# A change to a kernel

A Trainium2 kernel in raw Bass. Each change is traced through the code before it is run; then its result is given, and at the end why.

## The inputs

From the reference program:

~~~python
D_MODEL = 1024
BATCH = 1
SEQ = 256
DEPTH = 2
GRID_W = 64
CTX_LEN = 256
N_MIXERS = 2
EXPAND = 2
D_INNER = EXPAND * D_MODEL
HG_HEAD_DIM = 128
HG_HEADS = D_INNER // HG_HEAD_DIM
HG_CHUNK = 32
N_HG_LAYERS = (DEPTH + 1) // 2
MLA_NOPE_DIM = 128
MLA_ROPE_DIM = 64
MLA_V_DIM = 128
MLA_HEADS = D_INNER // MLA_V_DIM
MLA_Q_RANK = D_MODEL // 4
MLA_KV_RANK = D_MODEL // 8
MLA_SCALE = (MLA_NOPE_DIM + MLA_ROPE_DIM) ** -0.5
N_MLA_LAYERS = DEPTH // 2
ROPE_THETA = 10000.0
ROPE_AXIS_DIM = MLA_ROPE_DIM // 2
Q_BLOCK = 128
NORM_EPS = 1e-6
N_Q_HEADS = 8
N_KV_HEADS = 2
HEAD_DIM = 64
Q_PER_KV = N_Q_HEADS // N_KV_HEADS
ATTN_WIDTH = N_Q_HEADS * HEAD_DIM
KV_WIDTH = N_KV_HEADS * HEAD_DIM
WINDOW = 128
BLOCK = 128
ROPE_BASE = 10000.0
POOL_GROUPS = 4
POOL_GROUP_DIM = 64
POOL_WIDTH = POOL_GROUPS * POOL_GROUP_DIM
POOL_WINDOWS = (2, 4, 8, 16)
FOURIER_GROUPS = 4
FOURIER_GROUP_DIM = 64
FOURIER_WIDTH = FOURIER_GROUPS * FOURIER_GROUP_DIM
N_BRANCHES = 3
D_FF = 2816
def setup_inputs(seed=0):
    out = dict(first_inputs(seed))
    for name, value in second_inputs(seed + 1).items():
        if name != "x":
            out[name + "_2"] = value
    return out
def setup_inputs(seed=0):
    import zlib
    import numpy as np
    out = dict(_drawn_inputs(seed))
    spreads = {}
    factors = {'mla_qa_norm': 2.774,
     'ctx_2': 4.292,
     'norm_mix_2': 8.0,
     'norm_ffn_2': 8.0,
     'attn_sink_2': 8.0,
     'pool_scale_2': 8.0}
    for name, (base, spread) in spreads.items():
        noise = np.random.default_rng([zlib.crc32(name.encode()), seed]).standard_normal(out[name].shape)
        drawn = base * np.exp(spread * noise) if base else spread * noise
        out[name] = __import__('jax').numpy.asarray(drawn.astype(out[name].dtype))
    for name, factor in factors.items():
        out[name] = (out[name] * factor).astype(out[name].dtype)
    return out
~~~

## The kernel

This version passes the check below. Parts that the changes do not touch are left out, as marked.

~~~python
import concourse.bass as bass
from concourse import mybir
from contextlib import ExitStack, contextmanager
import numpy as np
D = 1024
KT = D // 128
CTX = 256
LAT = 256
T = CTX + LAT
NG = T // 128
EPS = 1e-6
HG_HEADS = 16
# ... lines 13 to 33 left out
class Steps:
    def __init__(self, eng, sem):
        self.eng, self.sem, self.n = eng, sem, 0
# ... lines 37 to 41 left out
    def link(self, ins):
        self.mark(ins)
        self.settle()
# ... lines 45 to 56 left out
class Ring:
# ... lines 58 to 62 left out
    def stage(self, name, slots, words, turns, parts, first_slot=0, at=0, total=None, turned=0, order=None):
# ... lines 64 to 66 left out
        for j in range(slots):
            lo, hi = at + j * words, at + (j + 1) * words
# ... lines 69 to 86 left out
    def fill(self, sp, name, copies, between=None):
# ... lines 88 to 117 left out
def build(nc, w, const, out):
    F32, I32 = mybir.dt.float32, mybir.dt.int32
    ALU, ACT, AX = mybir.AluOpType, mybir.ActivationFunctionType, mybir.AxisListType.X
    V, S, PE = nc.vector, nc.scalar, nc.tensor
    ctx = ExitStack()
    with ctx:
        def sb(name, words, dt=F32):
            return ctx.enter_context(nc.sbuf_tensor(name, [128, words], dt))[:, :]
        def sem(name):
            return ctx.enter_context(nc.semaphore(name))
        ps = ctx.enter_context(nc.psum_tensor("ps", [128, 8, 512], F32))[:, :, :]
# ... lines 129 to 131 left out
        xT = sb("xT", KT * T).rearrange("p (k t) -> p k t", k=KT)
        T_hg = xT.rearrange("p k t -> p (k t)").rearrange("p (s k t) -> p s k t", s=4, k=4)
        x_apart = nc.dram_tensor("x_apart", (128, KT * T), F32, kind="Internal").ap()
        hT = sb("hT", KT * T).rearrange("p (k t) -> p k t", k=KT)
        ring_mem = sb("ring_mem", Ring.WORDS)
        ident = sb("ident", 128)
        ones = sb("ones1024", 128)
        VEC = 520
        vecs = sb("vecs", VEC)
        COND, PRE, POST, MIX, FFN, FINAL, OG, QAG, KVG, PSC, ADAB, MODB, CONV = (
# ... lines 142 to 148 left out
        rstd = sb("rstd", T)
        root = sb("root", T)
# ... lines 151 to 161 left out
        at = Place()
# ... lines 163 to 165 left out
        at = Place()
# ... lines 167 to 187 left out
        at = Place()
# ... lines 189 to 206 left out
        at = Place()
# ... lines 208 to 230 left out
        poolm = at(2 * 4 * 256).rearrange("p (s g t) -> p s g t", s=2, g=4)
# ... lines 232 to 242 left out
        P1_mg = root
        up_free = pooled_at
        ctx2_in = view(pooled, (D, 2), (1, D))
        at = Place()
# ... lines 247 to 252 left out
        at = Place(up_free)
        S_up = at(2 * 4 * 512).rearrange("p (b s k n) -> p b s k n", b=2, s=4, k=4)
        T_up = at(3 * 4 * 256).rearrange("p (s k t) -> p s k t", s=3, k=4)
        U_up = at(3 * 256).rearrange("p (s t) -> p s t", s=3)
        P1_up = root
# ... lines 258 to 263 stand in the diff
        x_loaded, ctx2_loaded, vec_loaded, tab_loaded, msk_loaded = sem("x_loaded"), sem("ctx2_loaded"), sem("vec_loaded"), sem("tab_loaded"), sem("msk_loaded")
        dve_step, act_step, pool_step = sem("dve_step"), sem("act_step"), sem("pool_step")
        vec_turned, vec_ready, x_turned, x_copied = sem("vec_turned"), sem("vec_ready"), sem("x_turned"), sem("x_copied")
        rows_kept, mod_turned, coef_ready = sem("rows_kept"), sem("mod_turned"), sem("coef_ready")
# ... lines 268 to 273 left out
        squared, stat_summed, root_ready, normed, h_ready = (
            sem("squared"), sem("stat_summed"), sem("root_ready"), sem("normed"), sem("h_ready"))
# ... lines 276 to 282 left out
        y_kept, x_added, half_full = sem("y_kept"), sem("x_added"), sem("half_full")
# ... lines 284 to 302 left out
            sem("one_full"), sem("two_full"), sem("five_full"), sem("six_full"), sem("seven_full"))
        one_kept, two_kept, five_kept, seven_kept = sem("one_kept"), sem("two_kept"), sem("five_kept"), sem("seven_kept")
        s3_ready, s2_ready, s4_ready, t_ready, u_ready, whole_ready = (
# ... lines 306 to 311 stand in the diff
        ring.stage("hg_in", 5, 2048, PAIRS, [1] * 5)
        ring.stage("hg_out", 4, 2048, 2, [1] * 4)
        ring.stage("mla_a", 2, 2048, 1, [1, 2], first_slot=4, at=8192)
# ... lines 315 to 317 left out
        for l in range(2):
            ring.stage(f"in{l}", 5, 2048, 1, [1, 4, 4, 1, 1])
            ring.stage(f"merge{l}", 4, 2048, 4, [1, 1, 1, 4])
            ring.stage(f"out{l}", 4, 2048, 1, [1] * 4)
            ring.stage(f"up{l}", 4, 2048, 6, [2] * 4, first_slot=2, at=4096, total=FT, turned=2)
# ... lines 323 to 333 stand in the diff
            if name == "out":
# ... lines 335 to 344 stand in the diff
        def halves(l):
            n = T - CTX * l
            return [("_a", 0, n // 2), ("_b", n // 2, n)]
        h_base = {name: 8 * sum(p for _, p in HNORMS[:n]) for n, (name, _) in enumerate(HNORMS)}
        h_end = {name: h_base[name] + 8 * p for name, p in HNORMS}
        def norm_scalar(act, name, src, sq, n, between=lambda: None, at=0):
            k_n = dict(NORMS)[name]
            for k in range(k_n):
                S.activation(sq(k), src(k), ACT.Square).then_inc(squared, 1)
            between()
            if name in QUARTERED:
                act.wait_ge(quarters_summed, QUARTERED.index(name) + 1)
                act.wait_ge(normed, sq_base[name])
                S.activation(root[:, at:at + n], stat(name, n), ACT.Copy).then_inc(quarters_kept, 1)
            act.wait_ge(stat_summed, norm_no[name] + 1)
            if norm_no[name]:
                act.wait_ge(normed, sq_base[name])
            S.activation(root[:, at:at + n], stat(name, n), ACT.Sqrt, bias=eps, scale=32.0 if name in QUARTERED else 8.0 / k_n).then_inc(root_ready, 1)
        def quarters_tensor(pe, name, sq, n):
            pe.wait_ge(root_ready, norm_no[name])
            for k in range(8):
                pe.wait_ge(squared, sq_base[name] + k + 1)
                c = k % 4 * 32
                mm = PE.matmul(stat(name, n)[c:c + 32, :], ones[:, 0:32], sq(k), start=k < 4, stop=k >= 4)
            mm.then_inc(quarters_summed, 1)
        def whole_tensor(pe, name, n, at=0):
            pe.wait_ge(quarters_kept, QUARTERED.index(name) + 1)
            PE.matmul(stat(name, n), ones, root[:, at:at + n], start=True, stop=True).then_inc(stat_summed, 1)
        def norm_tensor(pe, name, sq, ones_, n):
            k_n = dict(NORMS)[name]
            if norm_no[name]:
                pe.wait_ge(root_ready, norm_no[name])
            for k in range(k_n):
                pe.wait_ge(squared, sq_base[name] + k + 1)
                mm = PE.matmul(stat(name, n), ones_, sq(k), start=k == 0, stop=k == k_n - 1)
            mm.then_inc(stat_summed, 1)
        def norm_vector(dve, st, name, n, at=0):
            dve.wait_ge(root_ready, norm_no[name] + 1)
            st.link(V.reciprocal(rstd[:, at:at + n], root[:, at:at + n]))
        def modulate_coef(st, scale, gain):
            V.scalar_tensor_tensor(coef, scale, 1.0, view(gain, (1, 8), (0, 2)), ALU.add, ALU.mult).then_inc(coef_ready, 1)
        def normed_vector(name, src, c0, c1, at=0):
            for k in range(8):
                V.tensor_tensor(hT[:, k, c0:c1], src(k), rstd[:, at:at + c1 - c0], ALU.mult).then_inc(normed, 1)
# ... lines 389 to 415 left out
        def mod_keep_scalar(act, number, bank, full, count):
# ... lines 417 to 419 left out
            S.activation(mod_rows, bank[:, 0:256], ACT.Copy).then_inc(rows_kept, 1)
# ... lines 421 to 425 left out
        def mod_add_vector(dve, number, bank, dst, group, bias):
            dve.wait_ge(mod_turned, number + 1)
            V.tensor_tensor(view(dst, (4, 4), (2, 2), (1, 2), at=group * 16), view(bank, (32, 4), (128, 2), (1, 2), at=256),
                            view(vecs, (2, 4), (1, 2), (0, 2), at=group * 8 + bias), ALU.add).then_inc(mod_ready, 1)
# ... lines 430 to 437 left out
        def modulate_scalar(act, name, shift, halves):
            act.wait_ge(coef_ready, coef_no[name] + 1)
            for k in range(8):
                act.wait_ge(normed, sq_base[name] + k + 1)
                for c in halves:
                    cols = slice(c * 256, c * 256 + 256)
                    S.activation(hT[:, k, cols], hT[:, k, cols], ACT.Identity, scale=coef[:, k, c:c + 1],
                                 bias=shift[:, k, c:c + 1]).then_inc(h_ready, 1)
        def modulate_part_scalar(act, name, part, shift, cols, c):
            act.wait_ge(coef_ready, coef_no[name] + 1)
            for k in range(8):
                act.wait_ge(normed, sq_base[name + part] + k + 1)
                S.activation(hT[:, k, cols], hT[:, k, cols], ACT.Identity, scale=coef[:, k, c:c + 1],
                             bias=shift[:, k, c:c + 1]).then_inc(h_ready, 1)
# ... lines 452 to 463 left out
        eps = sb("eps", 1)
# ... lines 465 to 480 left out
        def _(sp):
# ... lines 482 to 494 left out
            def mod_load(i, h):
                name, l, group = mod_tiles(i, h // 2)
                k0 = h % 2 * 4
                sp.dma_start(mod_mem, wk[name][l][:, k0:k0 + 4, bass.ds(group * MOD_COLS, MOD_COLS)]).then_inc(mod_loaded, 16)
# ... lines 499 to 503 left out
            sp.wait_ge(x_copied, KT)
            sp.dma_start(x_apart, xT.rearrange("p k t -> p (k t)")).then_inc(x_saved, 16)
# ... lines 506 to 530 left out
            sp.dma_start(xT.rearrange("p k t -> p (k t)"), x_apart).then_inc(x_back, 16)
# ... lines 532 to 553 left out
            def late_load(n):
# ... lines 555 to 558 left out
                elif n >= 3:
# ... lines 560 to 566 left out
            for l in range(2):
# ... lines 568 to 575 left out
                def merge(j, t):
                    if j < 3:
                        return [(strip(f"merge{l}", j, 8), wk["w_in_2"][l][:, :, bass.ds(t * 256 + (1280 + MG_ORDER[j] * 1024), 256)])]
                    s = strip(f"merge{l}", 3, 8)
                    cols = bass.ds(t * 256, 256)
# ... lines 581 to 584 left out
                ring.fill(sp, f"out{l}", lambda j, t: [(strip(f"out{l}", j, 8), wk["w_out_2"][l][:, :, j * 256:j * 256 + 256])])
                ring.fill(sp, f"up{l}", lambda j, f: [
                    (strip(f"up{l}", j, 8)[:, :, 0:128], wk["w_up_2"][l][:, :, f * 128:f * 128 + 128]),
# ... lines 588 to 593 stand in the diff
                sp.dma_start(out[0][g * 128:g * 128 + 128, :], o_out[:, g, :]).then_inc(out_stored, 16)
            sp.wait_ge(out_stored, 32)
        def wait_h(pe, name, k):
            pe.wait_ge(h_ready, h_base[name] + dict(HNORMS)[name] * (k + 1))
# ... lines 598 to 602 left out
        def ada_group_tensor(pe, t):
            for j in range(4):
# ... lines 605 to 616 left out
                elif j == 1:
# ... lines 618 to 1318 left out
                        ffn_norm_tensor(pe, l, "_a")
        def ffn_norm_tensor(pe, l, part):
            _, lo, hi = halves(l)["_a_b".index(part) // 2]
            pe.wait_ge(x_added, x_part(l, "out", part, 1 if part == "_a" else 7))
# ... lines 1323 to 1330 left out
        def up_tensor(pe, l):
# ... lines 1332 to 1339 left out
            def plain(f, between=lambda: None):
# ... lines 1341 to 1345 left out
                product(f, "P1", wj[:, 0:4, 0:128], hT[:, 0:4, a], (lambda k: wait_h(pe, f"ffn{l}_a", k)) if f == 0 else None)
                between()
                product(f, "P2", wj[:, 4:8, 0:128], hT[:, 4:8, a], (lambda k: wait_h(pe, f"ffn{l}_a", 4 + k)) if f == 0 else None)
            def third(f):
                pe.wait_ge(sums_ready, FT * l + f + 1)
                return product(f, "P3", S_up[:, f % 2, 3], hT[:, 4:8, b], (lambda k: wait_h(pe, f"ffn{l}_b", 4 + k)) if f == 0 else None)
# ... lines 1352 to 1378 left out
            ffn_norm_tensor(pe, l, "_b")
            for f in range(FT):
                if f == 0:
                    plain(1, lambda: whole_tensor(pe, f"ffn{l}_b", hw, at=hw))
                    pe.wait_ge(root_ready, norm_no[f"ffn{l}_b"] + 1)
# ... lines 1384 to 1388 left out
        def late_sum_tensor(pe, n):
# ... lines 1390 to 1393 left out
            if n >= 4:
                pe.wait_ge(x_added, x_part(0, "down", "_a", 3 if n == 4 else 7))
# ... lines 1396 to 1404 left out
        def down_tensor(pe, l):
            n = T - CTX * l
            name = f"down{l}"
            late_sums = {(0, 2, 0): 0, (0, 3, 6): 1, ("_a", 0, 6): 2, ("_a", 1, 20): 3, ("_a", 3, 12): 4, ("_b", 3, 4): 5} if l == 0 else {}
            late_turns = {(0, 2, 9): 0, (0, 3, 14): 1, ("_a", 0, 16): 2, ("_a", 2, 6): 3, ("_a", 3, 20): 4} if l == 0 else {}
# ... lines 1410 to 1426 left out
            for part, lo, hi in halves(l):
                for j in range(4):
                    ring.wait_loaded(pe, name, j, 1)
                    if part == "_b":
                        pe.wait_ge(x_added, x_part(l, "down", "_a", j))
                    if l == 0 and j == 3:
                        pe.wait_ge(mod_ready, LATE_FIRST + (4 if part == "_a" else 5))
# ... lines 1434 to 1441 stand in the diff
                        mm.then_inc(out_full, 1)
                        continue
                    strip_used(mm)
                    if j == 0:
                        pe.wait_ge(x_added, x_part(l, "down", "_a", 4))
# ... lines 1447 to 1461 stand in the diff
            pe.wait_ge(tab_loaded, 16)
            pe.wait_ge(x_loaded, 32)
            for k in range(KT):
                if k >= 4:
                    pe.wait_ge(x_copied, k - 3)
                for g in range(NG):
                    mm = PE.transpose(ps[:, k % 4, g * 128:g * 128 + 128], x_in[:, g, k * 128:k * 128 + 128], ident)
# ... lines 1469 to 1471 left out
            for n, rows in enumerate(VROWS):
                bank, col = (6, at_) if n < 5 else (4, 0)
                mm = PE.transpose(ps[:, bank, col:col + rows], v_in[n][0:rows, :], ident[0:rows, 0:rows])
                at_ += rows
            mm.then_inc(vec_turned, 1)
            norm_tensor(pe, "hg_pre", lambda k: hT[:, k, :], ones, T)
# ... lines 1478 to 1481 left out
            pe.wait_ge(x_copied, KT)
# ... lines 1483 to 1517 left out
            for idx, count in enumerate((4, 4, 4, 4, 4, 4, 4, 3, 6, EARLY)):
# ... lines 1519 to 1527 left out
            for l in range(2):
                n, c0 = T - CTX * l, CTX * l
                in_tensor(pe, l)
                attend_tensor(pe, l, lambda: spectra_tensor(pe, l))
                branches_tensor(pe, l)
                merge_tensor(pe, l)
# ... lines 1534 to 1541 stand in the diff
            m = idx % 2
            first_turn = isinstance(i, int) and i == 0
            if idx < 4:
# ... lines 1545 to 1549 left out
                S.activation(k_st[:, d, m * T:m * T + T], bank, ACT.Sigmoid, scale=-1.0).then_inc(act_freed, 1)
            elif idx < 8:
# ... lines 1552 to 1554 left out
            else:
                S.activation(v_st[:, 2 * m:2 * m + 2, :], bank, ACT.Copy).then_inc(act_freed, 1)
# ... lines 1557 to 1559 left out
        def hg_one_scalar(act, i, j):
# ... lines 1561 to 1565 left out
            S.activation(P1_hg, ps[:, 0, 0:256], ACT.Copy).then_inc(one_kept, 1)
        def hg_seven_scalar(act, i, j):
            act.wait_ge(seven_full, nth(i, j))
            S.activation(P57_hg[:, 256:512], ps[:, 1, 256:512], ACT.Copy).then_inc(seven_kept, 1)
        def hg_two_scalar(act, i, j):
# ... lines 1571 to 1576 left out
            S.activation(hg_part(j, 0, 256), ps[:, 0, 0:256], ACT.Copy).then_inc(two_kept, 1)
        def hg_five_scalar(act, i, j):
            act.wait_ge(five_full, nth(i, j))
            S.activation(P57_hg[:, 0:256], ps[:, 1, 0:256], ACT.Copy).then_inc(five_kept, 1)
        def hg_signed_scalar(act, i, j):
            act.wait_ge(whole_ready, nth(i, j))
            if j in (0, 3):
                S.activation(k_st[:, 1 - j // 3, :], hg_whole[j], ACT.Sigmoid, scale=-1.0).then_inc(act_freed, 1)
# ... lines 1585 to 1593 left out
        def hg_keys_scalar(act, i, term):
# ... lines 1595 to 1599 left out
            S.activation(view(K_c, (2 * h, PC // (2 * h)), (h, 2), (1, h)), comb(Kw, h), ACT.Copy).then_inc(kc_ready, 1)
# ... lines 1601 to 1604 left out
        def hg_turn_scalar(act, i):
            for n in range(4):
                act.wait_ge(kt_full, i * 4 + n + 1)
                d, half = divmod(n, 2)
                S.activation(kTw[:, d, half * 4:half * 4 + 4, :], ps[:, turned_banks(i)[n % 2], :], ACT.Copy).then_inc(kt_free, 1)
        def hg_square_scalar(act, i):
            for hd in range(2):
                act.wait_ge(o_full, raised(i * 2 + hd + 1))
                S.activation(o_sq[:, hd, :], ps[:, OB[hd], :], ACT.Square).then_inc(o_squared, 1)
        def hg_mean_scalar(act, i):
            for hd in range(2):
                act.wait_ge(ms_full, i * 2 + hd + 1)
                S.activation(hg_root[hd], ps[:, mean_banks(i)[hd], :], ACT.Sqrt, bias=eps, scale=8.0).then_inc(rt_ready, 1)
# ... lines 1618 to 1623 left out
        def hg_close_scalar(act):
            for j in range(4):
                wait_strip(act, "hg_out", j, 0)
                S.activation(hT[:, j, :], ps[:, YB[j], :], ACT.Copy).then_inc(y_kept, 1)
            for h in range(2):
# ... lines 1629 to 1631 left out
                for j in range(4):
# ... lines 1633 to 1636 left out
                    S.activation(hT[:, 4 + j, cols], ps[:, 4 - 4 * h + j, 0:256], ACT.Copy).then_inc(y_kept, 1)
                post_scalar(act, "hg_post" + part, [k + 1 + (4 * h if k >= 4 else 0) for k in range(8)], y_sq[:, :, cols], lo)
                def src(k):
                    act.wait_ge(x_added, 8 * h + k + 1)
# ... lines 1641 to 1643 left out
        def mla_close_scalar(act):
            def keep(t):
                for j in range(4):
                    wait_strip(act, "mla_out", j, t)
                    S.activation(hT[:, 4 * t + j, CTX:T], ps[:, 4 - 4 * t + j, 0:LAT], ACT.Copy).then_inc(y_kept, 1)
            keep(0)
            def ctx2(k):
                act.wait_ge(x_copied, KT + k // 2 + 1)
# ... lines 1652 to 1661 left out
        def mla_scalar(act):
# ... lines 1663 to 1701 left out
            def exps(u):
# ... lines 1703 to 1705 left out
                for hd in range(2):
                    ins = S.activation(Pm[:, u % 2, hd, :], ps[:, u % 2 * 2 + hd, :], ACT.Exp, scale=MLA_SCALE,
                                       bias=stm[:, u % 2, 1, hd:hd + 1], accum_out=stm[:, u % 2, 2, hd:hd + 1])
# ... lines 1709 to 1741 left out
        def attend_scalar(act, l):
            b = base(l)
            units = att_units(l)
            def exps(u):
# ... lines 1746 to 1750 left out
                for c in range(n):
                    h2, k0 = c * nk // T, c * nk % T
                    S.activation(sc[:, u % 2, h2, k0:k0 + nk], ps[:, att_banks(u) + h2, k0:k0 + nk], ACT.Exp, scale=ATT_SCALE,
                                 bias=stb[:, u % 2, 1, c:c + 1], accum_out=stb[:, u % 2, 3, c:c + 1])
# ... lines 1755 to 1772 left out
        def branches_scalar(act, l):
# ... lines 1774 to 1782 left out
            for gp in range(2):
                act.wait_ge(br_full, b["br"] + 6 + gp)
                S.activation(brT[:, 4 + gp, l * 256:T], ps[:, (3, 6)[gp], l * 256:T], ACT.Identity,
                             scale=vecs[:, PSC + 2 * l + gp:PSC + 2 * l + gp + 1]).then_inc(br_act_kept, 1)
            four(1)
        def merge_scalar(act, l):
            n = T - CTX * l
            hw = n // 2
            for s in range(MS):
                t, i = divmod(s, 3)
                wait_strip(act, f"merge{l}", i, t)
                S.activation(P1_mg[:, 0:hw], mg_region(l, s, "P1", hw), ACT.Copy).then_inc(mg_one_kept, 1)
# ... lines 1795 to 1799 left out
        def up_scalar(act, l):
# ... lines 1801 to 1804 left out
            for f in range(FT):
                act.wait_ge(strips_used, ring.stages[f"up{l}"]["first"] + f + 1)
                S.activation(P1_up[:, 0:n // 2], up_region(f, "P1", n // 2), ACT.Copy).then_inc(p1_kept, 1)
# ... lines 1808 to 1810 left out
                for part in range(2):
                    S.activation(acc[:, f % 2 * 2 + part, 0:n], C_up[f % 2][:, part, 0:n], ACT.Identity,
                                 scale=tap(l, 1, f, part)).then_inc(tap_ready, 1)
# ... lines 1814 to 1817 left out
        def _(act):
# ... lines 1819 to 1821 left out
            act.dma_start(sink, bass.AP(w["attn_sink_2"].tensor, 0, [[0, 128], [1, 16]])).then_inc(vec_loaded, 16)
            def first_rows():
                mod_keep_scalar(act, 0, ps[:, 4, :], strips_used, ring.stages["ada0"]["first"] + 4)
            def conditions():
                act.wait_ge(vec_ready, 1)
                S.activation(sil, vecs[:, 0:32], ACT.Sigmoid).then_inc(sig_c, 1)
# ... lines 1828 to 1880 left out
            def x_ready(l, name, part, cols):
                def src(k):
                    act.wait_ge(x_added, x_part(l, name, part, k))
                    return xT[:, k, cols]
                return src
            for l in range(2):
                c0 = CTX * l
                if l == 1:
                    for c, part in enumerate(("_a", "_b")):
                        cols = slice(c * 256, c * 256 + 256)
# ... lines 1891 to 1896 left out
                        norm_scalar(act, "mix1" + part, x_ready(0, "down", part, cols), lambda k: hT[:, k, cols], 256, late_rows, at=c * 256)
# ... lines 1898 to 1901 left out
                merge_scalar(act, l)
                for c, (part, lo, hi) in enumerate(halves(l)):
                    cols = slice(c0 + lo, c0 + hi)
# ... lines 1905 to 1917 stand in the diff
            if not first:
                dve.wait_ge(kt_full, i * 4)
            V.tensor_copy(Kw[:, 0:PC], k_st[:, 1, :])
# ... lines 1921 to 1924 left out
            V.tensor_tensor(view(Qw, (PC, 2), (1, PC)), view(q_st, (0, 2), (1, PC)), f_st, ALU.mult)
            if not first:
                dve.wait_ge(ms_full, i * 2)
            V.tensor_tensor(k_sum, k_st[:, 0, :], k_st[:, 1, :], ALU.add).then_inc(unpacked, 1)
        def hg_scores_vector(dve, st, i, term):
# ... lines 1930 to 1941 left out
            V.tensor_tensor(comb(Kw, h), comb(Kw, h), view(Tw, (2 * h, n), (-PC - h, 2), (0, h), at=PC + h), ALU.mult)
            dve.wait_ge(lv_full, i * 16 + 2 * term + 2)
            V.tensor_tensor(comb(Qw, h), comb(Qw, h), view(Tw, (2 * h, n), (PC - h, 2), (0, h), at=h), ALU.mult).then_inc(merged, 1)
# ... lines 1945 to 1948 left out
            st.link(V.tensor_tensor(view(Tw, (PC, 2), (2 * h, n)), view(Tw, (PC, 2), (2 * h, n)),
                                    view(Tw, (PC, 2), (2 * h, n), at=h), ALU.mult))
        def hg_states_vector(dve, st, i):
            for s in range(3):
                dve.wait_ge(st_full, i * 3 + s + 1)
                for hd in range(2):
                    for d in range(2):
# ... lines 1956 to 1959 left out
                        else:
                            tot = Tw[:, d * PC + (hd * 4 + CHAIN[d][s]) * 128:][:, 0:1]
                            ins = V.scalar_tensor_tensor(dst, St[:, d, hd, s - 1, :], tot, src, ALU.mult, ALU.add)
# ... lines 1963 to 1966 left out
        def hg_turned_vector(dve):
            a, b = slice(0, 256), slice(256, 512)
            dve.wait_ge(h_ready, h_end["hg_pre"])
# ... lines 1970 to 1981 left out
        def hg_gather_vector(dve, st, i, j):
# ... lines 1983 to 1986 left out
            V.tensor_tensor(P1_hg, P1_hg, ps[:, 0, 256:512], ALU.add).then_inc(u_ready, 1)
# ... lines 1988 to 1995 left out
            V.tensor_tensor(hg_part(j, 256, 512), hg_part(j, 256, 512), ps[:, 1, :], ALU.add).then_inc(whole_ready, 1)
            if j < 3:
                hg_sums_vector(dve, st, i, j + 1)
        def hg_read_gate_vector(dve, i, m):
            dve.wait_ge(sig_ready, i * 4 + (m + 1))
            V.tensor_tensor(view(oz, (1, T), at=(i * 2 + m) * T), z_hg[:, m * T:m * T + T], sg[:, m, :], ALU.mult).then_inc(dve_freed, 1)
        def hg_query_gate_vector(dve, i, m):
            dve.wait_ge(sig_ready, i * 4 + (m + 3))
            V.tensor_tensor(q_st[:, m * T:m * T + T], q_st[:, m * T:m * T + T], sg[:, m, :], ALU.mult).then_inc(dve_freed, 1)
        def hg_gate_vector(dve, i, idx):
# ... lines 2006 to 2009 left out
            if idx < 6:
                if idx == 4 and not first_turn:
                    dve.wait_ge(lv_full, i * 16 - 14)
                V.tensor_tensor(q_st[:, m * T:m * T + T], bank, sg[:, m, :], ALU.mult).then_inc(dve_freed, 1)
            else:
                V.tensor_tensor(view(oz, (1, T), at=(i * 2 + m) * T), bank, sg[:, m, :], ALU.mult).then_inc(dve_freed, 1)
# ... lines 2016 to 2018 left out
        def hg_read_vector(dve, st, i):
            for hd in range(2):
                zs = view(oz, (1, T), at=(i * 2 + hd) * T)
                st.link(V.tensor_tensor(zs, ps[:, OB[hd], :], zs, ALU.mult))
                V.scalar_tensor_tensor(zs, zs, vecs[:, OG:OG + 1], hg_root[hd], ALU.mult, ALU.mult).then_inc(o_ready, 1)
# ... lines 2024 to 2035 left out
        def hg_mods_vector(dve, i, s_):
            name, l, group = mod_tiles(i, s_)
            dst, bias = mod_target(name, l)
# ... lines 2039 to 2252 left out
        def out_vector(dve, l, part):
            c0 = CTX * l
            h, lo, hi = [(h, lo, hi) for h, (p, lo, hi) in enumerate(halves(l)) if p == part][0]
            for k in range(8):
# ... lines 2257 to 2262 left out
                add_gated(k, ps[:, 4 * h + k // 2, k % 2 * w_:k % 2 * w_ + w_], c0 + lo, mod_b[l][:, 16 + k, c:c + 1]).then_inc(x_added, 1)
        def up_turned_vector(dve, st, l):
            a, b, hw = up_halves(l)
            dve.wait_ge(h_ready, h_end[f"ffn{l}_b"])
# ... lines 2267 to 2275 left out
        def up_vector(dve, st, l):
            n, ns = T - CTX * l, 2 - l
            hw = n // 2
            def gather(f):
# ... lines 2280 to 2294 left out
                V.tensor_tensor(C[:, 0, hw:n], U(2), P("P3"), ALU.add).then_inc(c_ready, 1)
            def conv(f):
                dve.wait_ge(tap_ready, 2 * (FT * l + f + 1))
                dve.wait_ge(c_ready, FT * l + f + 1)
                for k, (d0, s0) in ((0, (1, 0)), (2, (0, 1))):
                    for part in range(2):
                        dst = view(acc, (256, ns), (1, 255), at=(f % 2 * 2 + part) * T + d0)
                        src = C_up[f % 2][:, part, 0:n].rearrange("p (s t) -> p s t", s=ns)[:, :, s0:s0 + 255]
                        ins = V.scalar_tensor_tensor(dst, src, tap(l, k, f, part), dst, ALU.mult, ALU.add)
# ... lines 2304 to 2307 left out
            def hidden(f):
# ... lines 2309 to 2311 left out
                V.tensor_tensor(hid[:, f, 0:n], acc[:, 2 * j, 0:n], sgf[:, j, 0:n], ALU.mult).then_inc(hid_ready, 1)
# ... lines 2313 to 2328 left out
        def late_pieces(dve, late, n0, n1):
            for n in range(n0, n1):
# ... lines 2331 to 2337 left out
                for k in range(2):
                    if q or k:
                        late.settle()
                    for c in late_conds(m):
# ... lines 2342 to 2344 left out
                        if q or k:
                            late.mark(V.scalar_tensor_tensor(dst, src, cond, dst, ALU.mult, ALU.add))
                        else:
                            late.mark(V.tensor_scalar(dst, src, cond, None, ALU.mult))
        def late_add(dve, n):
            mod_add_vector(dve, LATE_FIRST + n, late_bank(n), mod_b[1], LATE[n], MODB + 48)
        def down_first_vector(dve, l, late):
            for j in range(4):
# ... lines 2353 to 2355 left out
                        late_add(dve, j - 1)
                        late_pieces(dve, late, (8, 12)[j - 1], (9, 13)[j - 1])
                wait_strip(dve, f"down{l}", j, 0)
# ... lines 2359 to 2368 stand in the diff
                    wait_strip(dve, f"down{l}", j, 1)
                c = h if l == 0 else 1
                add_gated(4 + j, ps[:, 4 - 4 * h + j, 0:hi - lo], c0 + lo, mod_b[l][:, 44 + j, c:c + 1]).then_inc(x_added, 1)
                if l == 0 and part == "_a":
# ... lines 2373 to 2377 left out
        def _(dve):
            st, late = Steps(dve, dve_step), Steps(dve, late_summed)
            V.memset(ones, 1.0 / 1024)
            V.memset(eps, EPS)
# ... lines 2382 to 2384 left out
            for n, raised_sem in enumerate((rt_ready, o_ready, z_kept, pt_kept, pv_kept, gates_ready, mg_read, y_ready, hid_ready, o_full)):
# ... lines 2386 to 2388 left out
            def columns_in(k):
                dve.wait_ge(x_turned, k + 1)
                V.tensor_copy(xT[:, k, :], ps[:, k % 4, :]).then_inc(x_copied, 1)
            for k in range(KT):
                columns_in(k)
            dve.wait_ge(vec_turned, 1)
            V.tensor_copy(vecs[:, 0:432], ps[:, 6, 0:432])
            V.tensor_copy(vecs[:, 432:520], ps[:, 4, 0:88]).then_inc(vec_ready, 1)
            dve.wait_ge(sig_c, 1)
            dve.wait_ge(vec_ready, 1)
            V.tensor_tensor(view(sil_cols, (16, 2), (1, 2), (2, 8)), view(sil, (16, 2), (8, 2), (1, 8)),
                            view(vecs, (16, 2), (8, 2), (1, 8)), ALU.mult).then_inc(sil_ready, 1)
# ... lines 2401 to 2448 left out
            dve.wait_ge(h_ready, h_end["hg_pre"])
# ... lines 2450 to 2453 left out
            for c, part in enumerate(("_a", "_b")):
# ... lines 2455 to 2458 left out
                dve.wait_ge(x_added, 8 * c + 8)
                normed_vector("mla_pre" + part, lambda k: xT[:, k, cols], lo, lo + 256, at=lo)
            mla_vector(dve, st)
            dve.wait_ge(h_ready, h_end["mla_pre_b"])
# ... lines 2463 to 2465 left out
            dve.wait_ge(x_copied, KT + 4)
            normed_vector("mix0_a", lambda k: xT[:, k, 0:CTX], 0, CTX)
            post_vector(dve, st, "mla_post", 1)
            norm_vector(dve, st, "mix0_b", LAT, at=CTX)
            dve.wait_ge(x_added, 24)
            normed_vector("mix0_b", lambda k: xT[:, k, CTX:T], CTX, T, at=CTX)
            for l in range(2):
# ... lines 2473 to 2478 left out
                dve.wait_ge(h_ready, h_end[f"mix{l}_b"])
                modulate_coef(st, mod_b[l][:, 32:40, :], vecs[:, FFN + 8 * l:FFN + 8 * l + 8])
                for part, lo, hi in halves(l):
                    out_vector(dve, l, part)
                    norm_vector(dve, st, f"ffn{l}{part}", hi - lo, at=lo)
                    normed_vector(f"ffn{l}{part}", lambda k: xT[:, k, c0 + lo:c0 + hi], c0 + lo, c0 + hi, at=lo)
# ... lines 2485 to 2487 left out
                if l == 0:
                    dve.wait_ge(h_ready, h_end["ffn0_b"])
                    modulate_coef(st, mod_b[1][:, 8:16, :], vecs[:, MIX + 8:MIX + 16])
                for c, (part, lo, hi) in enumerate(halves(l)):
                    down_vector(dve, l, part, late)
                    if l == 0:
                        norm_vector(dve, st, "mix1" + part, 256, at=lo)
                        normed_vector("mix1" + part, lambda k: xT[:, k, lo:hi], lo, hi, at=lo)
                        if c == 0:
                            late_pieces(dve, late, 20, 24)
# ... lines 2498 to 2508 stand in the diff
            wait_apart(pool, act_freed, i * 6 + 4)
            nc.gpsimd.tensor_copy(Tw, f_st.rearrange("p d c -> p (d c)"))
            if not (isinstance(i, int) and i == 0):
# ... lines 2512 to 2515 left out
        def _(pool):
            pool.dma_start(ident, const["ident"]).then_inc(tab_loaded, 16)
# ... lines 2518 to 2532 left out
            for dst, name in ((cosb, "cosb"), (sinb, "sinb"), (rotb, "rotb"), (cosm, "cosm"), (sinm, "sinm"), (rotm, "rotm"),
                              (amask, "amask"), (poolm, "poolm"), (dftm, "dftm"), (dftc, "dftc")):
# ... lines 2535 to 2540 left out
            steps = Steps(pool, pool_step)
            steps.n = 1
            G = nc.gpsimd
            for l in range(2):
                a, b, hw = up_halves(l)
                h_rest, h_top = hT[:, 4:8, b], hT[:, 0:4, b]
                pool.wait_ge(h_ready, h_end[f"mix{l}_b"])
# ... lines 2548 to 2573 left out
def tables():
# ... lines 2575 to 2608 left out
    for g, win in enumerate((2, 4, 8, 16)):
        for u in range(LAT):
            lo, hi = max(u - win // 2, 0), min(u - win // 2 + win, LAT)
# ... lines 2612 to 2645 left out
~~~

## The check

Each version is built for the chip and then run in the instruction-level simulator with its race detector on. The run must end, and the outputs must be finite and agree with the reference within bounds. A version can fail by a data race, a semaphore race, a deadlock, NaN or inf, wrong values, a read of memory that it has not written, or a refusal by the build. The simulator fills memory that was never written with NaN and refuses most reads of bytes that still belong to an earlier tile.

## Change 1, to the kernel above

~~~diff
--- before.py
+++ after.py
@@ -258,6 +258,12 @@
         o_out = acc.rearrange("p b t -> p (b t)").rearrange("p (g d) -> p g d", g=2)
         late_w = [arena[:, up_free + j * 2048:up_free + (j + 1) * 2048].rearrange("p (k n) -> p k n", k=2) for j in range(3)]
         late_x = [arena[:, FT * T + b * 2048:FT * T + (b + 1) * 2048].rearrange("p (c n) -> p c n", c=2) for b in range(2)]
+        FINAL_BANK = (6, 4)
+        FINAL_PIECES = (((0, 0, 512), (1, 0, 512)), ((0, 0, 512), (1, 0, 384), (1, 384, 512)))
+        fin_sq, fin_part, fin_sum, fin_root, fin_rstd = (lambda g, n: root[:, 16 * g + n:16 * g + n + 1], lambda g: root[:, 16 * g + 4:16 * g + 5],
+                                                         lambda g: root[:, 16 * g + 5:16 * g + 6], lambda g: root[:, 16 * g + 6:16 * g + 7],
+                                                         lambda g: rstd[:, g:g + 1])
+        fin_gain = poolm.rearrange("p s g t -> p (s g t)")[:, 0:1024]
         sel = sb("sel", 63)
         loaded = [sem(f"slot{j}_loaded") for j in range(6)]
         strips_used = sem("strips_used")
@@ -306,6 +312,8 @@
             sem("s3_ready"), sem("s2_ready"), sem("s4_ready"), sem("t_ready"), sem("u_ready"), sem("whole_ready"))
         x_saved, x_back = sem("x_saved"), sem("x_back")
         tap_ready, conv_ready, sf_ready, hid_ready = sem("tap_ready"), sem("conv_ready"), sem("sf_ready"), sem("hid_ready")
+        fin_squared, fin_summed, fin_rooted, fin_inverted, fin_gained, gain_loaded = (
+            sem("fin_squared"), sem("fin_summed"), sem("fin_rooted"), sem("fin_inverted"), sem("fin_gained"), sem("gain_loaded"))
         o_turned, out_kept, out_copied, out_stored = sem("o_turned"), sem("out_kept"), sem("out_copied"), sem("out_stored")
         ring = Ring(ring_mem, loaded, strips_used)
         ring.stage("ada0", 4, 2048, 1, [1] * 4)
@@ -323,11 +331,11 @@
             ring.stage(f"down{l}", 4, FT * 128, 2, [1] * 4)
         NORMS = [("hg_pre", 8), ("hg_post_a", 8), ("mla_pre_a", 8), ("hg_post_b", 8), ("mla_pre_b", 8), ("qa", 2), ("kva", 1),
                  ("mix0_a", 8), ("mla_post", 8), ("mix0_b", 8), ("ffn0_a", 8), ("ffn0_b", 8), ("mix1_a", 8), ("mix1_b", 8), ("ffn1_a", 8), ("ffn1_b", 8),
-                 ("final_a", 8), ("final_b", 8)]
+                 ]
         norm_no = {name: n for n, (name, _) in enumerate(NORMS)}
         sq_base = {name: sum(k for _, k in NORMS[:n]) for n, (name, _) in enumerate(NORMS)}
         HNORMS = [("hg_pre", 2), ("mla_pre_a", 1), ("mla_pre_b", 1), ("mix0_a", 1), ("mix0_b", 1), ("ffn0_a", 1), ("ffn0_b", 1), ("mix1_a", 1), ("mix1_b", 1),
-                  ("ffn1_a", 1), ("ffn1_b", 1), ("final_a", 1), ("final_b", 1)]
+                  ("ffn1_a", 1), ("ffn1_b", 1)]
         coef_no = {name: n for n, name in enumerate(("hg_pre", "mla_pre", "mix0", "ffn0", "mix1", "ffn1"))}
         XB = dict(hg_out=0, mla_out=16, out0=24, down0=40, out1=52, down1=68)
         def x_part(l, name, part, k):
@@ -335,10 +343,10 @@
                 return XB[f"out{l}"] + (8 if part == "_b" else 0) + k + 1
             return XB[f"down{l}"] + (4 if part == "_b" and k >= 4 else 0) + k + 1
         QUARTERED = ["hg_post_a", "mla_pre_a", "hg_post_b", "mix0_a", "mla_post", "mix0_b", "ffn0_a", "ffn0_b", "mix1_a", "mix1_b",
-                     "ffn1_a", "ffn1_b", "final_a"]
+                     "ffn1_a", "ffn1_b"]
         STATS = {"hg_post_a": (4, 0), "mla_pre_a": (5, 0), "hg_post_b": (6, 0), "mla_pre_b": (7, 0),
                  "kva": (6, 0), "mix0_a": (4, 0), "mla_post": (6, 0), "mix0_b": (7, 0), "ffn0_a": (0, 0), "ffn0_b": (7, 0), "mix1_a": (4, 0), "mix1_b": (6, 0), "ffn1_a": (0, 0), "ffn1_b": (7, 0),
-                 "final_a": (4, 0), "final_b": (5, 0)}
+                 }
         def stat(name, n):
             bank, col = STATS.get(name, (STAT, 0))
             return ps[:, bank, col:col + n]
@@ -588,6 +596,7 @@
                     (strip(f"up{l}", j, 8)[:, :, 128:256], wk["w_up_2"][l][:, :, f * 128 + D_FF:f * 128 + D_FF + 128])])
                 ring.fill(sp, f"down{l}", lambda j, t: [(strip(f"down{l}", j, FT), wk["w_down_2"][l][:, :, bass.ds(t * 512 + j * 128, 128)])],
                           late_loads if l == 0 else None)
+            sp.dma_start(fin_gain, bass.AP(w["norm_final_2"].tensor, 0, [[0, 128], [1, 1024]])).then_inc(gain_loaded, 16)
             for g in range(2):
                 sp.wait_ge(out_kept, g + 1)
                 sp.wait_ge(out_copied, g + 1)
@@ -1434,8 +1443,8 @@
                     wj = strip(name, j, FT)
                     for k in range(FT):
                         late((part, j, k))
-                        if part == "_b" and j == 1 and k == 4:
-                            whole_tensor(pe, ("mix1_a", "final_a")[l], hi - lo)
+                        if l == 0 and part == "_b" and j == 1 and k == 4:
+                            whole_tensor(pe, "mix1_a", hi - lo)
                         mm = PE.matmul(ps[:, (4 if part == "_a" else 0) + j, 0:hi - lo], wj[:, k, :], hid[:, k, lo:hi],
                                        start=k == 0, stop=k == FT - 1)
                     if part == "_a":
@@ -1447,15 +1456,16 @@
                         if l == 0:
                             quarters_tensor(pe, "mix1_a", lambda k: hT[:, k, 0:CTX], CTX)
                         else:
-                            quarters_tensor(pe, "final_a", lambda k: hT[:, k, 0:128], 128)
-                    if j == 2 and l == 1:
-                        final_tensor(pe, "_a")
-        def final_tensor(pe, part):
+                            final_tensor(pe, "_a", range(KT))
+                            final_tensor(pe, "_b", range(4))
+        def final_tensor(pe, part, pieces):
             g = "_a_b".index(part) // 2
-            for k in range(KT):
-                wait_h(pe, "final" + part, k)
-                mm = PE.transpose(ps[:, (6, 2)[g] + k // 4, k % 4 * 128:k % 4 * 128 + 128], hT[:, k, g * 128:g * 128 + 128], ident)
-                if k % 4 == 3:
+            if g == 0:
+                pe.wait_ge(x_added, x_part(1, "down", "_a", 7))
+            for k in pieces:
+                pe.wait_ge(x_added, x_part(1, "down", part, k))
+                mm = PE.transpose(ps[:, FINAL_BANK[g] + k // 4, k % 4 * 128:k % 4 * 128 + 128], xT[:, k, CTX + g * 128:CTX + g * 128 + 128], ident)
+                if k % 4 == 3 or (g == 1 and k == 6):
                     mm.then_inc(o_turned, 1)
         @block.tensor
         def _(pe):
@@ -1534,8 +1544,7 @@
                 out_tensor(pe, l)
                 up_tensor(pe, l)
                 down_tensor(pe, l)
-            norm_tensor(pe, "final_b", lambda k: hT[:, k, 128:256], ones, 128)
-            final_tensor(pe, "_b")
+            final_tensor(pe, "_b", range(4, KT))
         def hg_project_scalar(act, i, idx):
             wait_projected(act, i, idx)
             bank = ps[:, idx % 2, :]
@@ -1905,13 +1914,15 @@
                     norm_scalar(act, f"ffn{l}{part}", x_ready(l, "out", part, cols), lambda k: hT[:, k, lo:hi], hi - lo, at=lo)
                     modulate_part_scalar(act, f"ffn{l}", part, mod_b[l][:, 24:32, :], cols, c if l == 0 else 1)
                 up_scalar(act, l)
-            for g, (part, lo, hi) in enumerate(halves(1)):
-                norm_scalar(act, "final" + part, x_ready(1, "down", part, slice(CTX + lo, CTX + hi)), lambda k: hT[:, k, lo:hi], 128, at=lo)
-                for k in range(8):
-                    act.wait_ge(normed, sq_base["final" + part] + k + 1)
-                    S.activation(hT[:, k, lo:hi], hT[:, k, lo:hi], ACT.Identity, scale=vecs[:, FINAL + k:FINAL + k + 1]).then_inc(h_ready, 1)
-                act.wait_ge(o_turned, 2 * g + 2)
-                S.activation(o_out[:, g, 512:1024], ps[:, (6, 2)[g] + 1, :], ACT.Copy).then_inc(out_copied, 1)
+            for g in range(2):
+                for n, (b, lo, hi) in enumerate(FINAL_PIECES[g]):
+                    act.wait_ge(o_turned, 2 * g + n + 1)
+                    S.activation(hT[:, 3 * g + n, lo:hi], ps[:, FINAL_BANK[g] + b, lo:hi], ACT.Square, accum_out=fin_sq(g, n)).then_inc(fin_squared, 1)
+                act.wait_ge(fin_summed, g + 1)
+                S.activation(fin_root(g), fin_sum(g), ACT.Sqrt, bias=eps, scale=1.0 / 1024).then_inc(fin_rooted, 1)
+                act.wait_ge(fin_inverted, g + 1)
+                act.wait_ge(fin_gained, g + 1)
+                S.activation(o_out[:, g, 0:512], o_out[:, g, 0:512], ACT.Copy, scale=fin_rstd(g)).then_inc(out_copied, 1)
         def hg_unpack_vector(dve, st, i):
             first = isinstance(i, int) and i == 0
             dve.wait_ge(act_freed, i * 6 + 4)
@@ -2359,10 +2370,32 @@
                 for c in range(l, 2):
                     ins = add_gated(j, ps[:, j, (c - l) * 256:(c - l) * 256 + 256], c * 256, mod_b[l][:, 40 + j, c:c + 1])
                 ins.then_inc(x_added, 1)
+        def final_gain_vector(dve, g):
+            if g == 0:
+                dve.wait_ge(gain_loaded, 16)
+            dve.wait_ge(o_turned, 2 * g + 1)
+            V.tensor_tensor(o_out[:, g, 0:512], ps[:, FINAL_BANK[g], :], fin_gain[:, 0:512], ALU.mult).then_inc(fin_gained, 1)
+        def final_vector(dve, steps, g):
+            dve.wait_ge(fin_squared, 2 * g + 2)
+            if g == 0:
+                V.tensor_tensor(fin_sum(g), fin_sq(g, 0), fin_sq(g, 1), ALU.add).then_inc(fin_summed, 1)
+            else:
+                steps.link(V.tensor_tensor(fin_part(g), fin_sq(g, 0), fin_sq(g, 1), ALU.add))
+                dve.wait_ge(fin_squared, 5)
+                V.tensor_tensor(fin_sum(g), fin_part(g), fin_sq(g, 2), ALU.add).then_inc(fin_summed, 1)
+            dve.wait_ge(fin_rooted, g + 1)
+            V.reciprocal(fin_rstd(g), fin_root(g)).then_inc(fin_inverted, 1)
+            dve.wait_ge(fin_inverted, g + 1)
+            V.scalar_tensor_tensor(o_out[:, g, 512:1024], ps[:, FINAL_BANK[g] + 1, :], fin_rstd(g), fin_gain[:, 512:1024],
+                                   ALU.mult, ALU.mult).then_inc(out_kept, 1)
         def down_vector(dve, l, part, late):
             c0 = CTX * l
             h, lo, hi = [(h, lo, hi) for h, (p, lo, hi) in enumerate(halves(l)) if p == part][0]
             for j in range(4):
+                if l == 1 and part == "_b" and j == 1:
+                    final_gain_vector(dve, 0)
+                    final_vector(dve, None, 0)
+                    final_gain_vector(dve, 1)
                 if part == "_a":
                     dve.wait_ge(out_full, 8 * l + 4 + j + 1)
                 else:
@@ -2498,11 +2531,8 @@
                             late_add(dve, 4)
                         else:
                             late_add(dve, 5)
-                    else:
-                        norm_vector(dve, st, "final" + part, 128, at=lo)
-                        normed_vector("final" + part, lambda k: xT[:, k, CTX + lo:CTX + hi], lo, hi, at=lo)
-                        dve.wait_ge(o_turned, 2 * c + 1)
-                        V.tensor_copy(o_out[:, c, 0:512], ps[:, (6, 2)[c], :]).then_inc(out_kept, 1)
+                    elif c == 1:
+                        final_vector(dve, st, 1)
         def move_pool(pool, i):
             if not (isinstance(i, int) and i == 0):
                 pool.wait_ge(st_ready, i)
~~~

### Trace

**1. Hunks in order.**
- Names: `FINAL_BANK = (6, 4)`, `FINAL_PIECES`, scalar columns in `root` and `rstd`, and `fin_gain` on the first 1024 words of `poolm`.
- Six new semaphores.
- `NORMS`, `HNORMS`, `QUARTERED`, `STATS` lose the `final_*` entries.
- SP: a broadcast DMA of `norm_final_2` into `fin_gain`, `gain_loaded` +16.
- PE: `whole_tensor` only for l == 0. `final_tensor` transposes `xT` instead of `hT`, into banks 6/7 for `_a` and 4/5 for `_b`, partly after j == 0 of part `_b`.
- ACT: Square with `accum_out`, Sqrt, then a scaled Copy inside `o_out`.
- DVE: gain multiply, sum, reciprocal and final multiply, called at j == 1 of part `_b` and at the end.

**2. Lists.** Do the earlier numbers shift? All removed entries are last in their lists, so `norm_no`, `sq_base`, `h_base` and the `QUARTERED` indices before them stay. The removed waits on `normed`, `h_ready`, `root_ready` and `quarters_kept` go together with their producers. Closed.

**3. x_added values.** For l = 1, n = 256, with halves 0:128 and 128:256. `XB["down1"]` = 68. The first four increments (69..72) finish chunks 0-3 over all 256 columns. Part `_a` gives 73..76 and part `_b` gives 77..80.
`final_tensor(pe, "_a", range(KT))` waits for 76, so chunks 0-7 of columns 256:384 are final. `_b` with k = 0..3 waits 69..72, and chunks 0-3 are final there too. `_b` with k = 4..7 waits 77..80.
While PE reads chunk 4 at 256:384, DVE may add to chunk 4 at 384:512, which is disjoint. Closed.

**4. Banks before the transposes.** Part `_a` products are in banks 4+j, and `add_gated(4 + j, ps[:, 4 - 4 * h + j, ...])` reads them. At 76 all four have been read, so banks 4-7 are free. Part `_b` products use banks 0-3, so no open group shares a bank with a transpose. The Trainium skill says a `first_mm` clears bits, not data, and four transposes may share a bank. Closed.

**5. o_turned.** `_a`: k=3 gives 1, k=7 gives 2. `_b`: k=3 gives 3, k=6 gives 4, k=7 gives 5. ACT waits `2 * g + n + 1`: 1, 2, then 3, 4, 5, matching pieces bank 6, bank 7, bank 4, bank 5 0:384, bank 5 384:512. DVE gains wait for 1 and 3. Each value covers the columns read.

**6. Can it hang?** PE after j = 0 of `_b` waits for 76, whose DVE adds need only part `_a` products. DVE does j = 0 of `_b` on the strip count that PE raised before the transposes, then waits for `gain_loaded` 16 and `o_turned` 1.
ACT gives `fin_squared` 2. DVE sums (`fin_summed` 1), ACT roots (`fin_rooted` 1), DVE inverts, ACT copies after `fin_gained` 1, already raised.
`final_gain_vector(dve, 1)` needs only `o_turned` 3, which PE raises before j = 1. DVE then adds j = 1..3, PE passes 77..80, ACT reaches `fin_squared` 5, and DVE waits 4 and then 5. No cycle. SP's gain load follows the down1 fill, which PE frees with no need of the gain. SP then waits for 1 and 2 on both output semaphores, and each is raised once per g.

**7. Is `poolm` free for the gain?** Its masks are needed in both layers. The printed Pool load of `poolm` stands before the layer loop, so the layer 0 up, hidden and late regions must leave it intact, and layer 1 uses the same regions. `Place` offsets are left out.
The last readers are PE branches of layer 1. `down1` has two turns, and its second turn overwrites strips that PE released in its first, which PE issues after the branches. The Trainium skill states that MATMULs complete in program order, so the DMA follows those reads. The transfer is 1024 words into 2048. `gain_loaded` has one producer and the full 16 is awaited.

**8. root, rstd, hT, acc.** `P1_up = root` was read during up1. ACT's first `fin_sq` write follows `o_turned` 1, hence `x_added` 76 and all DVE work of up1. Columns: g=0 uses 0, 1, 5, 6; g=1 uses 16, 17, 18, 20, 21, 22. No column is shared.
Square outputs go to `hT` chunks 0, 1, 3, 4, 5, whose up1 readers precede the down products. `o_out` is `acc`; its last uses are before `hid_ready`, which the down products need. Closed.

**9. DVE chains.** `fin_part` is followed by `steps.link`, which marks and settles before the next read. With g = 0 `steps` is None and unused. The reciprocal raises `fin_inverted`, and DVE waits on it before using `fin_rstd` as a pointer scalar, which the Trainium skill requires on this engine. ACT's accumulator outputs are read only after `fin_squared`.
Its in-place Copy waits for `fin_gained`, so the write by DVE has landed.

**10. Operands.** The gain multiply has one PSUM and one SBUF input, as has the final multiply, plus an SBUF scalar. Is Copy with a `[128, 1]` scale accepted? The Trainium skill gives ACTIVATE pointer scales and says only that Copy gets its own operand handling. The scale form for Copy is not printed elsewhere in this kernel, so a small build risk stays.

**11. Values.** Partition is token, free is feature. `accum_out` sums squares over 1024 features in two or three pieces. Sqrt takes sum/1024 + 1e-6. Columns 0:512 become x·gain·rstd, and 512:1024 become x·rstd·gain. This is the old norm without the matmul statistics. Step 3's chunks are final, so the numbers agree.

**12. PSUM sharing.** At `o_turned` 1, ACT squares bank 6 and DVE multiplies out of bank 6, with nothing ordering the two reads; the same holds at 3 for bank 4. At `o_turned` 4, ACT reads bank 5 columns 0:384 while PE may write 384:512 after 80.
The Trainium skill counts both pairings as `PSUM_COLLISION` on the chip. By bytes, the first is read against read, and the second is disjoint columns. Whether the simulator's detector judges by bank or by bytes is not shown. No overlapping bytes have an unordered write. This is the one real opening, and it remains undecided.

**13. Weighing.** Counts, lifetimes, layout and arithmetic close. The riskiest new access is ACT's read of bank 5 0:384 beside PE's transpose k = 7. `(g == 1 and k == 6)` orders the bytes it reads, but not the bank. A bank-level detector would make this a data race, possibly already at bank 6. A byte-level detector lets it through. The forecast leans to a pass, with B the main alternative and H behind it.

Verdict before the run: it passes the check (chance of passing: 66 in 100).

### Result

The version failed with a data race.

~~~text
PsumBankConflict: PSUM bank conflict (core 0): Activation READ(ps) and the earlier DVE READ(ps) both use PSUM bank 6, partitions 0-31, and nothing orders them: the earlier instruction is DVE instruction #2234 and engine Activation is only synchronized with DVE instructions through #2232.
Prior Instruction I-13508 : DVE TensorTensor wait:S[o_turned]>=1 out=[dt.float32@arena_set+11264:[[29100, 128], [1, 512]]] in=[dt.float32@ps_set+3072:[[4096, 128], [1, 512]], dt.float32@arena_set+17208:[[29100, 128], [1, 512]]] op=AluOpType.mult  update:S[fin_gained]++1
Current Instruction I-9792 : ACT Activation wait:S[o_turned]>=1 out=[dt.float32@hT_set:[[4096, 128], [1, 512]], dt.float32@root_set:[[512, 128], [1, 1]]] in=[dt.float32@ps_set+3072:[[4096, 128], [1, 512]], 0, 1, 0] func=ActivationFunctionType.Square  update:S[fin_squared]++1
~~~

## Trying a fix

Step 12 found it: DVE's gain multiply and ACT's Square both read bank 6 on `o_turned` 1, and likewise bank 4 on 3. Its bank 5 pair needs curing too. `fin_squared` can order each pair while keeping the early pieces.

~~~diff
--- before.py
+++ after.py
@@ -1465,4 +1465,6 @@
             for k in pieces:
                 pe.wait_ge(x_added, x_part(1, "down", part, k))
+                if g == 1 and k == 7:
+                    pe.wait_ge(fin_squared, 4)
                 mm = PE.transpose(ps[:, FINAL_BANK[g] + k // 4, k % 4 * 128:k % 4 * 128 + 128], xT[:, k, CTX + g * 128:CTX + g * 128 + 128], ident)
                 if k % 4 == 3 or (g == 1 and k == 6):
@@ -2375,4 +2377,5 @@
                 dve.wait_ge(gain_loaded, 16)
             dve.wait_ge(o_turned, 2 * g + 1)
+            dve.wait_ge(fin_squared, 2 * g + 1)
             V.tensor_tensor(o_out[:, g, 0:512], ps[:, FINAL_BANK[g], :], fin_gain[:, 0:512], ALU.mult).then_inc(fin_gained, 1)
         def final_vector(dve, steps, g):
~~~

`fin_squared` 1 and 3 mark the Squares of banks 6 and 4; 4 marks the read of bank 5 before transpose 7. ACT reaches count 3 after its first Copy, whose `fin_inverted` and `fin_gained` DVE has raised. Count 4 needs only `o_turned` 4 from k = 6. No cycle appears, and later increments follow the counted ones. The final multiplies already follow all Squares. A hidden lifetime fault in `poolm` or wrong values remain the main risks. Chance of passing: 86 in 100.

The patched version passed the check.

The run confirms that both waits fit without a deadlock and that the values hold; the patched version was not run on a chip. Completion increments now order the reads of banks 6 and 4, and the `k == 7` write in bank 5, so this is a cure; no run tested the hunk for `k == 7` alone. It gives up the overlap within each pair. "The final multiplies already follow all Squares" holds for g = 1; the final multiply of g = 0 follows only the Squares of g = 0, which is enough, since it reads bank 7.

## Why change 1 failed

The deciding rule is on the Trainium skill's PSUM page: two engines on one bank and quadrant need an order, two reads included, and disjoint columns do not excuse them. Before the change, DVE copied the first final bank and ACT the next one, so the output copies never shared a bank. The page measured ScalarE-read with VectorE-read raising `PSUM_COLLISION`, with mostly wrong data for colliding readers.

The trace in hindsight. Step 12 found the pair and then discounted it: "By bytes, the first is read against read". It left open that the detector might go by bytes. The PSUM page, which the step itself cited, makes bank and quadrant the unit, and the message shows that the simulator's detector reports two reads of one bank.

Step 13 named bank 5 as the riskiest access and bank 6 second, although bank 6 is reached earlier, and its lean to a pass was wrong.

The bank 5 opening in step 12 is a second fault by the same rule. ACT's piece at `o_turned` 4 reads 0:384, while the k = 7 transpose waited only for `x_added` 80. The failing run stopped before reaching it, and the patched version closes it with `pe.wait_ge(fin_squared, 4)`. Step 10's doubt about the scaled Copy was no build fault: the failing version was built, and the patched version keeps the line and passed.

To carry over. When a change lets two engines access one PSUM bank in the same quadrant on the same semaphore value, or on counts that do not order them, look for an order between the two accesses, by a direct wait or a chain of waits, even if both only read or their columns are disjoint.
